# A change to a kernel

A Trainium2 kernel in Tile. Each change is traced through the code before it is run; then its result is given, and at the end why.

## The inputs

From the reference program:

~~~python
D_MODEL = 1024
BATCH = 1
SEQ = 256
DEPTH = 4
GRID_W = 64
CTX_LEN = 256
N_MIXERS = 3
EPS = 1e-6
NEG_INF = -1e30
ROPE_BASE = 10000.0
ADA_STD = 0.02
A_HEADS = 16
A_KV_HEADS = 4
A_HEAD_DIM = 64
A_WINDOW = 128
A_BLOCK = 128
A_WIDTH = A_HEADS * A_HEAD_DIM
A_KV_WIDTH = A_KV_HEADS * A_HEAD_DIM
A_IN = 2 * A_WIDTH + 2 * A_KV_WIDTH
B_HEADS = 8
B_NOPE = 128
B_ROPE = 64
B_VDIM = 128
B_Q_RANK = 256
B_KV_RANK = 128
B_BLOCK = 128
B_WIDTH = B_HEADS * B_VDIM
B_IN = B_Q_RANK + B_KV_RANK + B_ROPE + B_WIDTH
C_HEADS = 4
C_QK_DIM = 128
C_V_DIM = 256
C_QK_WIDTH = C_HEADS * C_QK_DIM
C_WIDTH = C_HEADS * C_V_DIM
C_CONV = 5
C_CHUNK = 128
C_IN = 2 * C_QK_WIDTH + 3 * C_WIDTH + 4 * C_HEADS
F_BIAS = 3.0
DEPTH_2 = 1
ATTN_HEADS = 8
ATTN_HD = 64
ATTN_WIDTH = ATTN_HEADS * ATTN_HD
DILATED_PATTERNS = ((128, 1), (512, 4), (2048, 16))
ATTN_BLOCK = 128
DN_HEADS = 4
DN_KD = 128
DN_VD = 128
DN_QK_WIDTH = DN_HEADS * DN_KD
DN_V_WIDTH = DN_HEADS * DN_VD
CONV_K = 4
DN_CHUNK = 64
def setup_inputs(seed=0):
    out = dict(first_inputs(seed))
    for name, value in second_inputs(seed + 1).items():
        if name != "x":
            out[name + "_2"] = value
    return out
def setup_inputs(seed=0):
    import zlib
    import numpy as np
    out = dict(_drawn_inputs(seed))
    spreads = {}
    factors = {'l0_sink': 8.0,
     'l1_g_qa': 3.266,
     'l3_sink': 8.0,
     'norm1_w_2': 4.444,
     'dt_bias_2': 4.01,
     'dn_norm_w_2': 7.798,
     'b_router_2': 64.0,
     'b1_2': 64.0,
     'b2_2': 64.0,
     'norm2_w_2': 8.0}
    for name, (base, spread) in spreads.items():
        noise = np.random.default_rng([zlib.crc32(name.encode()), seed]).standard_normal(out[name].shape)
        drawn = base * np.exp(spread * noise) if base else spread * noise
        out[name] = jnp.asarray(drawn.astype(out[name].dtype))
    for name, factor in factors.items():
        out[name] = (out[name] * factor).astype(out[name].dtype)
    return out
~~~

## The kernel

This version passes the check below. Parts that the changes do not touch are left out, as marked.

~~~python
from contextlib import ExitStack
import numpy as np
import concourse.bass as bass
import concourse.tile as tile
from concourse import mybir
from concourse._compat import with_exitstack
F32 = mybir.dt.float32
F32R = mybir.dt.float32r
BF16 = mybir.dt.bfloat16
I32 = mybir.dt.int32
AF = mybir.ActivationFunctionType
ALU = mybir.AluOpType
AX = mybir.AxisListType
PSUM = bass.MemoryType.PSUM
# ... lines 15 to 36 left out
def tile_model(ctx: ExitStack, tc: tile.TileContext, A, out):
    nc = tc.nc
    V, S, G, T = nc.vector, nc.scalar, nc.gpsimd, nc.tensor
    const = ctx.enter_context(tc.tile_pool(name="const", bufs=1))
    dram = ctx.enter_context(tc.tile_pool(name="dram", bufs=1, space=bass.MemoryType.DRAM))
    ph1 = ctx.enter_context(ExitStack())
    def right(name, bufs):
        return ph1.enter_context(tc.tile_pool(name=name, bufs=bufs, side="right"))
    hpool = ctx.enter_context(tc.tile_pool(name="hpool", bufs=4, side="right"))
# ... lines 46 to 52 left out
    ps = psst.enter_context(tc.tile_pool(name="ps", bufs=2, space=PSUM))
    split = ctx.enter_context(tc.tile_pool(name="split", bufs=SPLIT))
# ... lines 55 to 59 left out
    ident = cb[:, 0:128]
    selg = cb[:, 128:132]
# ... lines 62 to 68 left out
    slots = const.tile([128, 64], F32, name="slots")
# ... lines 70 to 82 left out
    def two_parts(hi, lo, src):
        S.activation(hi, src, AF.Copy)
        V.tensor_tensor(lo, src, hi, op=ALU.subtract)
    def wsplit(src, shape, pool=None, bufs=None, hl=None):
        r = load(src, shape)
        n = int(np.prod(shape))
        if hl is None:
            hl = (pool or split).tile([128, 2, 1024], F32R, name="wp", tag="w", bufs=bufs if pool else None)
        parts = [hl[:, j, 0:n] for j in range(2)]
        if len(shape) == 2:
            parts = [t.rearrange("p (a b) -> p a b", b=shape[1]) for t in parts]
# ... lines 94 to 99 left out
    def psum(tag, shape=(512,), rows=128, bufs=None):
        if len(shape) == 1:
            return ps.tile([rows, shape[0]], F32, name=tag, tag=tag, bufs=bufs)
        return ps.tile([rows, *shape], F32, name=tag, tag=tag, bufs=bufs)
    def mm(o, l, r, start=True, stop=True):
        return T.matmul(o, l, r, start=start, stop=stop)
    def evac(o, i):
        cnt[0] += 1
        if cnt[0] % 2:
            S.activation(o, i, AF.Copy)
        else:
            V.tensor_copy(o, i)
    def rstd(dst, ms, n, post=1.0):
# ... lines 113 to 122 left out
        S.activation(th, src, AF.Tanh, scale=0.5)
        th2 = small.tile([128, w], F32, name="silu_t2", tag="silu_t2")
        V.tensor_scalar(th2, th, 0.5, 0.5, ALU.mult, ALU.add)
        V.tensor_tensor(dst, th2, src, op=ALU.mult)
# ... lines 127 to 134 left out
    mods = {}
    def begin_mods(i):
        mods[i] = later(ada_layer, i) if i < 4 else later(ada_mixer if i == 4 else ada_experts)
# ... lines 138 to 144 left out
    def quarters(p, ls, chs, start, stop):
        def prod(g):
            return mm(p[32 * g:32 * g + 32, :], ls[g // 2], chs[g // 2][:, g % 2, :], start, stop)
        first = prod(2)
# ... lines 149 to 177 left out
        V.tensor_tensor(m, p, brow, op=ALU.add)
# ... lines 179 to 193 left out
    def halves(m, tag="th"):
        hl = [tmp.tile([128, 512], F32R, name="bc" + nm, tag=tag) for nm in "hl"]
# ... lines 196 to 201 left out
    def gate_bcast(m, nj, pool, tag, bufs=None, ptag="t"):
        gs = []
        parts = halves(m)
# ... lines 205 to 230 left out
        for hh in range(2):
            S.activation(hT[0][hh][:, :, t * 128:(t + 1) * 128], x[t][:, hh * 512:(hh + 1) * 512].rearrange("p (a b) -> p a b", b=128),
                         AF.Square, accum_out=ms[:, hh:hh + 1])
        r = small.tile([128, 1], F32, name="rs", tag="rs")
# ... lines 235 to 242 left out
        for hh in range(2):
# ... lines 244 to 260 left out
        sl = slice(t * 128, (t + 1) * 128)
# ... lines 262 to 280 left out
    def out_proj(wsrc, ozT, tts, gt, pool, after):
# ... lines 282 to 284 left out
        def prod(o, k, t, w):
            sl = slice(t * 128, (t + 1) * 128)
            mm3(o, [u[:, k, sl] for u in oz], [u[:, k % 2, :] for u in w], k == 0, k == 7)
# ... lines 288 to 317 left out
    def hand_on(i, n):
        nxt = mods[i]
# ... lines 320 to 328 left out
        S.activation(th, src, AF.Tanh, scale=0.5)
        V.scalar_tensor_tensor(dst, th, 1.0, src, ALU.add, ALU.mult)
    def rope(raw):
        b = tmp.tile([128, 256], F32, name="ropeb", tag="ropeb")
        for q in range(4):
            to, of = [slice(32 * j, 32 * j + 32) for j in (q, q ^ 1)]
# ... lines 335 to 338 left out
        V.tensor_tensor(b, b, ropeS, op=ALU.mult)
# ... lines 340 to 390 left out
        for hh in range(2):
# ... lines 392 to 405 left out
    def layer_a(i, need_ctx, hT):
        NQ = 512 if need_ctx else 256
        nj = 2 if need_ctx else 1
        with ExitStack() as st:
# ... lines 410 to 454 left out
            for t in range(8):
# ... lines 456 to 466 left out
                nm = small.tile([128, 8], F32, name="nm", tag="nm")
# ... lines 468 to 558 left out
    def layer_b(i, hT):
        scale = 192.0 ** -0.5
        with ExitStack() as st:
# ... lines 562 to 568 left out
            def parts(name, src, bufs=2):
                hl = [lp.tile([128, 512], F32R, name=name + nm, tag=name + nm, bufs=bufs) for nm in "hl"]
# ... lines 571 to 607 left out
            for part in range(2):
                w1 = [wsplit(A["l1_w_" + ("qa", "kv")[part]][c], (4, (256, 192)[part])) for c in range(2)]
# ... lines 610 to 620 left out
            for h in range(8):
# ... lines 622 to 652 left out
                nm = small.tile([128, 4], F32, name="nmb", tag="nm")
# ... lines 654 to 711 left out
    def layer_c(i, hT):
        with ExitStack() as st:
# ... lines 714 to 781 left out
            for d in range(2):
                rs = slice(32 * d, 32 * d + 32)
                last = 127 if d == 0 else 0
# ... lines 785 to 925 left out
    def mixer(hT):
        ring0 = ring_pool(0)
        with ExitStack() as st:
# ... lines 929 to 1104 left out
            for t in range(2):
                po = psum("o", (4, 128), bufs=1)
                for cc in range(2):
                    rs = slice(64 * cc, 64 * cc + 64)
                    first = t == 0 and cc == 0
# ... lines 1110 to 1144 left out
            for pr in range(4):
# ... lines 1146 to 1153 left out
                for hf in range(2):
                    h0 = 64 * hf
                    pT = lp.tile([128, 2, 256], F32, name="apT", tag="apT", bufs=2)
                    for t in range(2):
# ... lines 1158 to 1163 left out
                        nm = small.tile([128, 1], F32, name="anm", tag="anm")
                        V.tensor_scalar(nm, mx, -0.125, None, ALU.mult)
                        den = small.tile([128, 1], F32, name="aden", tag="aden")
                        S.activation(e[:, 0:w], e[:, 0:w], AF.Exp, scale=0.125, bias=nm, accum_out=den)
# ... lines 1168 to 1170 left out
                        for kb in range(t + 1):
                            T.transpose(tp[:, kb, :], e[:, kb * 128:(kb + 1) * 128], ident)
                        evac(pT[:, 0:t + 1, t * 128:(t + 1) * 128], tp[:, 0:t + 1, :])
                    pTs.append(pT)
                for hf in range(2):
                    vs = lambda kb: vat[:, kb, pr // 2, (2 * pr % 4 + hf) * 64:(2 * pr % 4 + hf + 1) * 64]
                    rs = slice(64 * hf, 64 * hf + 64)
                    mm(o[rs, 0:128], vs(0), pTs[hf][:, 0, 0:128])
                    mm(o[rs, 128:256], vs(0), pTs[hf][:, 0, 128:256], True, False)
                    mm(o[rs, 128:256], vs(1), pTs[hf][:, 1, 128:256], False, True)
                evac(mixT[0][:, pr, :], o)
            more_ring(split, SPLIT)
            gt = gate_bcast(mods[4][2], 1, tmp, "xn")
        rt["late"] = prepare()
# ... lines 1185 to 1188 left out
        last = hpool.tile([128, 2, 2, 512], F32, name="wlast", tag="w")
        for j in range(2):
            nc.sync.dma_start(last[:, j], A["w_out_2"][1, order[2 + j]])
            ws.append(last[:, j])
        more_ring(hpool, 1)
        for t, pieces in enumerate((((0, 512), (512, 512)), ((0, 512), (512, 256), (768, 256)))):
            ms = small.tile([128, 3], F32, name="ms", tag="ms")
            part = psum("o", (128,), bufs=1)
            lg = psum("ada", (32,), bufs=1)
            for j, (c0, n) in enumerate(pieces):
                y = psum("s" if t == 0 or j == 2 else "mm", (n,))
                for i, c in enumerate(order):
                    for q in range(2):
                        k = 2 * c + q
                        w = ws[4 * (c0 // 512) + i][:, q, c0 % 512:c0 % 512 + n]
                        last = mm(y, mixT[k // 4][:, k % 4, t * 128:(t + 1) * 128], w, i + q == 0, i + q == 4)
                if j == 2:
                    rt["y"] = last
                sl = slice(c0, c0 + n)
# ... lines 1208 to 1211 left out
                logits(t, c0 // 128, n // 128, part, lg)
# ... lines 1213 to 1231 left out
    w1s, w2s = {}, {}
    order = [(e + j, c) for e in range(-1, 32) for j, cs in ((1, range(8)), (0, range(8, 12))) for c in cs if 0 <= e + j < 32]
    def ring_pool(i):
        return ctx.enter_context(tc.tile_pool(name=f"ring{i}", bufs=RING[i], reuse_waits="tile"))
    def more_ring(pool, n):
        rings.extend([pool] * n)
        for _ in range(n):
# ... lines 1239 to 1241 left out
    def wload(at=[0]):
        e, c = order[at[0]]
        t = rings[at[0] % (SPLIT + sum(RING) + 4)].tile([128, 2048], F32, name="w", tag="w")
        at[0] += 1
        if c < 8:
            nc.sync.dma_start(t, A["w1_2"][e, c * 128:(c + 1) * 128, :])
            w1s.setdefault(e, []).append(t)
        else:
            c -= 8
            if e < 31:
                t = t.rearrange("p (a b) -> p a b", b=1024)
                nc.sync.dma_start(t, A["w2_2"][e, c * 256:(c + 1) * 256, :].rearrange("(a p) d -> p a d", p=128))
            else:
                t = t.rearrange("p (a b) -> p a b", b=512)
                src = A["w2_2"][e, c % 2 * 512:c % 2 * 512 + 512, c // 2 * 512:c // 2 * 512 + 512].rearrange("(a p) d -> p a d", p=128)
                step = 2 if c == 3 else 4
# ... lines 1258 to 1267 stand in the diff
            b1f = x[2 + j][0:96].rearrange("p (a b) -> p a b", b=512)
            nc.sync.dma_start(b1f, A["b1_2"][:, 2 * j:2 * j + 2])
            b1fs.append(b1f)
    def prepare():
        late = rt["pool"] = ctx.enter_context(tc.tile_pool(name="late", bufs=1))
        b1p = late.tile([96, 4, 512], BF16, name="b1p")
        sel = late.tile([96, 32], BF16, name="sel")
        for p in range(3):
            rs = slice(32 * p, 32 * p + 32)
            S.activation(sel[rs], ident[rs, rs], AF.Copy)
        for g in range(0, 4, 2):
            b1f = b1fs[g // 2]
            S.activation(b1p[:, g:g + 2], b1f, AF.Copy)
            for p in (1, 2, 2):
                rs = slice(32 * p, 32 * p + 32)
                V.tensor_tensor(b1f[rs], b1f[rs], b1p[rs, g:g + 2], op=ALU.subtract)
                S.activation(b1p[rs, g:g + 2], b1f[rs], AF.Copy)
        b2 = late.tile([128, 256], F32, name="b2")
        nc.sync.dma_start(b2, A["b2_2"])
# ... lines 1287 to 1297 stand in the diff
        rt["cM"] = tmp.tile([128, 256], F32, name="cM", tag="ropeb")
        nc.sync.dma_start(rt["cM"], A["cM"])
        w = tmp.tile([128, 256], F32, name="wr", tag="ropeb")
        nc.sync.dma_start(w, A["w_router_2"])
        w = rt["wr"] = w.rearrange("p (a b) -> p a b", b=32)
        for nm in ("pos", "gate"):
            rt[nm] = const.tile([128, 2, 32], F32, name=nm)
# ... lines 1305 to 1309 left out
        for q in range(4):
            rs = slice(32 * q, 32 * q + 32)
            S.activation(rt["id4"][rs], ident[rs, rs], AF.Copy)
        a, b = mods[5][0:2]
        p = psum("ada", (32,), bufs=1)
        for k in range(8):
            mm(p, b[:, k].to_broadcast([128, 128]), w[:, k], k == 0, k == 7)
        V.tensor_tensor(rt["zb"][:, 1], p, smc("brouter"), op=ALU.add)
        V.tensor_tensor(w, w, a.to_broadcast([128, 8, 32]), op=ALU.mult)
    def normed(t, ms):
        h = x[2 + t]
        r = small.tile([128, 1], F32, name="rs", tag="rs")
# ... lines 1322 to 1326 left out
    def modulate(dst, src, ks):
        a, b = mods[5][0:2]
        for i, k in enumerate(ks):
            if k % 2:
                S.activation(dst[:, i, :], src[:, i, :], AF.Identity, scale=a[:, k], bias=b[:, k])
            else:
                V.tensor_scalar(dst[:, i, :], src[:, i, :], a[:, k], b[:, k], ALU.mult, ALU.add)
    def logits(t, k0, n, part, lg):
        tp = psum("t", (4, 128))[:, 0:n]
        for q in range(n):
            T.transpose(tp[:, q, :], x[t][:, (k0 + q) * 128:(k0 + q + 1) * 128], ident)
        f = tmp.tile([128, 4, 128], F32, name="xT", tag="rows", bufs=2)[:, 0:n]
        last = k0 + n == 8
        for q in range(0, n, 2):
            evac(f[:, q:q + 2], tp[:, q:q + 2])
        ahead = 8 if t == 0 else 6
        for q in range(n):
            k = k0 + q
            if k < ahead:
                mm(part[32 * (k % 4):32 * (k % 4) + 32], rt["wr"][:, k, :], f[:, q, :], k < 4, k + 4 >= ahead)
            else:
                rt["last"] = mm(lg, f[:, q, :], rt["wr"][:, k, :], False, k == 7)
            if k == ahead - 1:
                s = tmp.tile([128, 512], F32, name="rows", tag="rows", bufs=2)[:, 0:128]
                evac(s, part)
                mm(lg, s, rt["id4"], True, t == 0)
    def choose(t, p, r):
        l, gr, eq, rk, sel = [rt[nm][:, t] for nm in ("lg", "gr", "eq", "rk", "sel")]
# ... lines 1355 to 1360 left out
        V.tensor_scalar(eq, l, top[:, 3:4], None, ALU.is_equal)
        V.reduce_sum(left, gr, axis=AX.X)
# ... lines 1363 to 1365 left out
        V.tensor_tensor(sel, gr, eq, op=ALU.add)
        rt["top"][t] = top
    def gates(t):
        l, gr, sel = [rt[nm][:, t] for nm in ("lg", "gr", "sel")]
        left = small.tile([128, 1], F32, name="left", tag="left")
        nmx = small.tile([128, 1], F32, name="nmx", tag="nmx")
        V.tensor_scalar(nmx, rt["top"][t][:, 0:1], -1.0, None, ALU.mult)
        S.activation(gr, l, AF.Exp, bias=nmx)
        V.tensor_tensor(gr, gr, sel, op=ALU.mult)
        V.reduce_sum(left, gr, axis=AX.X)
# ... lines 1376 to 1400 stand in the diff
        pos, sel = rt["pos"], rt["sel"]
        tri, one = rt["cM"][:, 0:128], rt["cM"][:, 128:256]
        p = rtile(0) if t else psum("t", (32,))
        mm(p, tri, sel[:, t], True, t == 0)
        if t:
            mm(p, one, sel[:, 0], False, True)
        V.scalar_tensor_tensor(pos[:, t], p, 1.0, sel[:, t], ALU.add, ALU.mult)
        V.tensor_scalar(pos[:, t], pos[:, t], -1.0, None, ALU.add)
        if t == 0:
            rt["P"] = new_P()
        for j in range(2):
            V.tensor_scalar(rt["P"][:, t, slices(j)], slots, pos[:, t, j:j + 1], None, ALU.is_equal)
    def gather_first(t, k0=0, k1=8):
        if t == k0 == 0:
            rt["px"] = [u().rearrange("p (a b) -> p a b", b=128)[:, 0:2] for u in (gtile, gtile, ytile, ytile)]
        for k in range(k0, k1):
            mm(rt["px"][k // 2][:, k % 2], xc[:, t, k * 128:(k + 1) * 128], rt["P"][:, t], t == 0 and k % 2 == 0, t == 1 and k % 2 == 1)
    def route():
        one, sel = rt["cM"][:, 128:256], rt["sel"]
        rt["pe"] = ctx.enter_context(tc.tile_pool(name="pe", bufs=1, space=PSUM, reuse_waits="tile"))
        with tc.issue_after(rt["y"].ins):
# ... lines 1422 to 1428 stand in the diff
            mm(p, one, sel[:, u], u == 0, u == 1)
        num = const.tile([1, 32], I32, name="num")
        V.tensor_copy(num, p[0:1, :])
        rt["hg"] = new_hg(0)
        gather_first(1)
        x0 = rt["x0"] = rt["pool"].tile([128, 8, 128], F32, name="xq", tag="xq")
# ... lines 1435 to 1437 left out
        return rt["pos"], rt["gate"], num
    def experts(pos, gate, num):
        h = xc
        with ExitStack() as st:
            ep = st.enter_context(tc.tile_pool(name="ep", bufs=1, side="right", reuse_waits="tile"))
# ... lines 1443 to 1461 stand in the diff
                        py = ytile()
                        for c in range(2):
                            mm(py[:, 256 * c:256 * c + 256], gT[:, 2 * hh + c], b2)
                        sl = slice(hh * 512, (hh + 1) * 512)
                        w = ep.tile([128, 512], F32, name="gm", tag="gm")
                        V.tensor_tensor(w, py, g2f[:, sl], op=ALU.mult)
                        V.tensor_tensor(y[:, t, sl], y[:, t, sl], w, op=ALU.add)
            def onehots(P, e, s0=0):
                for t in range(2):
                    at = pos[:, t, e:e + 1]
                    if s0:
                        ats = ep.tile([128, 1], F32, name="ats", tag="ats")
                        V.tensor_scalar(ats, at, -float(s0), None, ALU.add)
                        at = ats
                    V.tensor_scalar(P[:, t], slots, at, None, ALU.is_equal)
            def gather(P, n, dst, ks, ps=None):
                w, first = n * 64, None
                step = min(512 // w, ks[1] - ks[0])
                for k0 in range(ks[0], ks[1], step):
                    p = (gtile() if ps is None else ps).rearrange("p (a b) -> p a b", b=w)
                    for t in range(2):
                        for k in range(k0, k0 + step):
                            i = mm(p[:, k - k0, :], h[:, t, k * 128:(k + 1) * 128], P[:, t, :], t == 0 and k == k0, t == 1 and k == k0 + step - 1)
# ... lines 1485 to 1502 stand in the diff
            def announce(after, label):
                with tc.issue_after(after.ins):
                    tc.mark_branch_hint_location(label, "LikelyTaken", [mybir.EngineType.PE])
# ... lines 1506 to 1512 stand in the diff
            def swiglu(gate, up, um, rs=slice(0, 128)):
                gm = ep.tile([128, 512], F32, name="gm", tag="gm")[rs]
                V.tensor_scalar(gm, gate, 7.0, None, ALU.min)
                S.activation(um, gm, AF.Sigmoid, scale=1.702)
                V.tensor_tensor(gm, gm, um, op=ALU.mult)
                V.tensor_scalar(um, up, -7.0, 7.0, ALU.max, ALU.min)
                V.scalar_tensor_tensor(um, um, 1.0, gm, ALU.add, ALU.mult)
            def act_T(um):
                tp = gtile()
                aT = ep.tile([128, 4, 128], F32, name="aT", tag="aT")
                for q in range(4):
# ... lines 1524 to 1550 stand in the diff
            aT1 = xs1[:, 0:4]
            gT1 = xs1[:, 4:8].rearrange("p a b -> p (a b)")
            def half(g):
                return slice(64 * g, 64 * g + 64)
            def gather_more(e, j, ps):
                P1 = new_P1()
                onehots(P1, e, 64 * j)
                return gather(P1, 1, xs1, (0, 8), ps)
            def up_more(e, hgs, g, k0=0, k1=8):
# ... lines 1560 to 1599 stand in the diff
                if part == 0:
                    Pq[q] = new_P()
                    for j in range(2):
                        onehots(Pq[q][:, :, slices(j)], 2 * q + j)
                    xq[q] = (ep if q % 2 else rt["pool"]).tile([128, 8, 128], F32, name="xq", tag="xq")
                gather(Pq[q], 2, xq[q], (4 * part, 4 * part + 4))
# ... lines 1606 to 1683 stand in the diff
                while len(w1s.get(e, ())) < 8:
                    wload()
# ... lines 1686 to 1720 stand in the diff
            rs = [few[:, 4 + t:5 + t] for t in range(2)]
            def squares(t, hh):
                dump = ep.tile([128, 512], F32, name="fdump", tag="gm")
                S.activation(dump, y[:, t, hh * 512:(hh + 1) * 512], AF.Square, accum_out=ms[t][:, hh:hh + 1])
                if hh == 1:
                    rstd2(rs[t], ms[t])
            def times_fn(t):
# ... lines 1728 to 1768 stand in the diff
                for hh in (1, 0):
                    sl = slice(hh * 512, (hh + 1) * 512)
                    if hh:
                        V.scalar_tensor_tensor(y[:, t, sl], y[:, t, sl], r, fn[:, sl], ALU.mult, ALU.mult)
                    else:
# ... lines 1774 to 1783 left out
def _consts():
    f = np.float32
    ident = np.eye(128, dtype=f)
# ... lines 1787 to 1790 left out
    ropeC = np.cos(ang)[:, idx].T.astype(f)
    ropeS = np.sin(ang)[:, idx].T.astype(f)
    ropeS[np.arange(128) % 64 < 32] *= -1
    selg = np.zeros((128, 4), f)
    for b in range(2):
        for j in range(2):
            selg[32 * b + j, 2 * b + j] = 1.0
            selg[32 * (b + 2) + j, 2 * b + j] = 1.0
    consts = np.concatenate([ident, selg], axis=1)
# ... lines 1800 to 1818 left out
    return {"consts": consts, "crope": crope, "maskA": maskA, "cC": cC, "cH": cH,
            "cM": np.concatenate([1 - ge, np.ones((128, 128), f)], axis=1),
            "slots": np.broadcast_to(np.arange(64).astype(f), (128, 64))}
def _layout(inp):
# ... lines 1823 to 1827 left out
    def put(name, a):
        o, w = SM[name]
        s[:, o:o + w] = a
    def cols(v):
        return v.reshape(-1, 128).T
    def rep(v):
        return np.broadcast_to(v.reshape(1, -1), (128, v.size))
    put("c", inp["c"].reshape(128, 8))
    put("cc", inp["c_ctx"].reshape(128, 8))
    put("c2", inp["c_2"].reshape(128, 8))
    for i in range(4):
        put(f"gpre{i}", cols(inp[f"l{i}_g_pre"]))
    order = np.array(HEAD).reshape(-1)
    for i in (0, 3):
        put(f"sink{i}", rep(inp[f"l{i}_sink"][order]))
    put("gqa", cols(inp["l1_g_qa"]))
    put("gkva", cols(inp["l1_g_kva"]))
    put("conv", inp["l2_conv"].reshape(5, 8, 128).transpose(2, 1, 0).reshape(128, 40))
    put("bgate", rep(inp["l2_b_gate"]))
    put("ghead", cols(inp["l2_g_head"]))
    put("norm1", cols(inp["norm1_w_2"][0]))
    put("norm2", cols(inp["norm2_w_2"][0]))
    put("convw", inp["conv_w_2"][0].reshape(4, 12, 128).transpose(2, 1, 0).reshape(128, 48))
    put("alog", rep(inp["A_log_2"][0]))
    put("dtb", rep(inp["dt_bias_2"][0]))
    put("dnw", cols(inp["dn_norm_w_2"][0]))
    put("brouter", rep(inp["b_router_2"][0]))
# ... lines 1855 to 1867 left out
    for hh in range(2):
# ... lines 1869 to 1943 left out
~~~

## The check

Each version is built for the chip and then run in the instruction-level simulator with its race detector on. The run must end, and the outputs must be finite and agree with the reference within bounds. A version can fail by a data race, a semaphore race, a deadlock, NaN or inf, wrong values, a read of memory that it has not written, or a refusal by the build. The simulator fills memory that was never written with NaN and refuses most reads of bytes that still belong to an earlier tile. Tile gives a tile its slot at its first write; tiles of one tag take their slots in the order in which the code first writes them, while other ready work may be reordered; a deadlock over slots is found when the kernel is built.

## Change 1, to the kernel above

~~~diff
--- before.py
+++ after.py
@@ -1258,10 +1258,10 @@
                 for a in range(0, 4, step):
                     nc.sync.dma_start(t[:, a:a + step], src[:, a:a + step])
             w2s.setdefault(e, []).append(t)
-    def w2_tile(e, kk, hh):
+    def w2_tile(e, kk, c):
         if e < 31:
-            return w2s[e][kk // 2][:, kk % 2, hh * 512:(hh + 1) * 512]
-        return w2s[e][2 * hh + kk // 4][:, kk % 4, :]
+            return w2s[e][kk // 2][:, kk % 2, c * 256:(c + 1) * 256]
+        return w2s[e][2 * (c // 2) + kk // 4][:, kk % 4, c % 2 * 256:c % 2 * 256 + 256]
     rt = {}
     def load_b1():
         for j in range(2):
@@ -1287,11 +1287,13 @@
         return b1p, sel, b2
     def rtile(g, n=32):
         return rt["pe"].tile([128, 512], F32, name=f"hg{g}", tag=f"hg{g}")[:, 0:n]
-    def gate_halves():
-        g2 = rt["g2"] = rt["pool"].tile([128, 512], F32, name="g2")
-        p = rtile(1, 512)
-        for b in range(2):
-            mm(p[64 * b:64 * b + 64], selg[:, 2 * b:2 * b + 1].to_broadcast([128, 64]), mods[5][2])
+    def quarter(c):
+        return slice(32 * c, 32 * c + 32)
+    def gate_quarters():
+        g2 = rt["g2"] = rt["pool"].tile([128, 256], F32, name="g2")
+        p = rtile(1, 256)
+        for c in range(4):
+            mm(p[quarter(c)], selg[:, 2 * (c // 2):2 * (c // 2) + 1].to_broadcast([128, 32]), mods[5][2][:, 256 * (c % 2):256 * (c % 2) + 256])
         evac(g2, p)
     b1fs = []
     def begin_route():
@@ -1376,25 +1378,24 @@
         V.reciprocal(left, left)
         V.tensor_scalar(rt["gate"][:, t], gr, left, None, ALU.mult)
     def new_P():
-        return rt["pool"].tile([128, 2, 128], F32, name="P2", tag="P2")
+        return rt["pool"].tile([128, 2, 128], F32, name="P2", tag="P2", bufs=2)
     def slices(j):
         return slice(64 * j, 64 * j + 64)
     def block(hg, b):
-        if len(hg.shape) == 2:
-            return hg[32 * b:32 * b + 32, :], 32
-        return hg[64 * (b % 2):64 * (b % 2) + 64, b // 2, :], 64
+        return hg[quarter(b)]
     def bias(e, hg):
         for b in range(4):
-            o, n = block(hg, b)
             r = 4 * (e % 8) + b
-            i = mm(o, rt["late"][1][:, r:r + 1].to_broadcast([96, n]), rt["late"][0][:, e // 8], True, False)
+            i = mm(block(hg, b), rt["late"][1][:, r:r + 1].to_broadcast([96, 32]), rt["late"][0][:, e // 8], True, False)
         return i
     def gtile():
         return rt["pe"].tile([128, 512], F32, name="g", tag="g", bufs=2)
     def ytile():
         return rt["pe"].tile([128, 512], F32, name="py", tag="py", bufs=2)
+    def htile():
+        return rt["pe"].tile([128, 512], F32, name="hg", tag="hg", bufs=2)
     def new_hg(e):
-        hg = rt["pe"].tile([128, 2, 512], F32, name="hg", tag="hg")
+        hg = htile()
         bias(e, hg)
         return hg
     def places(t):
@@ -1422,7 +1423,7 @@
             gather_first(0, 0, 4)
         with tc.issue_after(rt["last"].ins):
             gather_first(0, 4)
-            gate_halves()
+            gate_quarters()
         places(1)
         p = rtile(1)
         for u in range(2):
@@ -1443,19 +1444,20 @@
             pe = rt["pe"]
             y = xl
             (b1p, sel, b2), g2 = rt["late"], rt["g2"]
-            def add_b2():
-                g2f = ep.tile([128, 1024], F32, name="g2f", tag="yeh")
-                tmps = ep.tile([128, 1024], F32, name="tmps", tag="yel")
+            def add_b2(room):
+                g2f = room[:, 0:2].rearrange("p a b -> p (a b)")
+                gT = room[:, 2].rearrange("p (a b) -> p a b", b=128)
+                g4 = xs1.rearrange("p a b -> p (a b)").rearrange("p (a b) -> p a b", b=128)
                 for b in range(2):
                     p = gtile()
-                    mm(p, ident[:, 64 * b:64 * b + 1].to_broadcast([128, 128]), g2)
+                    for c in (2 * b, 2 * b + 1):
+                        mm(p[:, 256 * (c % 2):256 * (c % 2) + 256], ident[:, 32 * c:32 * c + 1].to_broadcast([128, 128]), g2)
                     evac(g2f[:, b * 512:(b + 1) * 512], p)
-                g4, gT = [tmps[:, 512 * i:512 * i + 512].rearrange("p (a b) -> p a b", b=128) for i in range(2)]
                 V.memset(g4, 0.0)
                 for t in range(2):
                     tp = gtile()
                     for c in range(4):
-                        V.tensor_copy(g4[:, c, 32 * c:32 * c + 32], gate[:, t])
+                        V.tensor_copy(g4[:, c, quarter(c)], gate[:, t])
                         T.transpose(tp[:, c * 128:(c + 1) * 128], g4[:, c], ident)
                     evac(gT.rearrange("p a b -> p (a b)"), tp)
                     for hh in range(2):
@@ -1485,18 +1487,22 @@
                             first = first or i
                     modulate(dst[:, k0:k0 + step, :], p, range(k0, k0 + step))
                 return first
-            def transposed(P, dst):
+            def four(o, P, t, s0, r, start=True, stop=True):
+                for c in range(4):
+                    mm(o[quarter(c)], P[:, t, s0:s0 + 32], r, start, stop)
+            def transposed(P, starts, dst):
                 p = gtile()
-                for t in range(2):
-                    T.transpose(p[:, t * 128:(t + 1) * 128], P[:, t], ident)
-                evac(dst, p[:, 0:256])
+                for j, s0 in enumerate(starts):
+                    for t in range(2):
+                        four(p[:, 256 * j + 128 * t:256 * j + 128 * t + 128], P, t, s0, ident)
+                evac(dst, p[:, 0:256 * len(starts)])
             def slot_gates(P, e, gs):
                 p = gtile()
                 for j in range(2):
-                    for t in range(2):
-                        for hh in range(2):
-                            mm(p[64 * hh:64 * hh + 64, j:1 + j], P[:, t, slices(j)], gate[:, t, e + j:e + j + 1], t == 0, t == 1)
-                V.tensor_copy(gs, p[:, 0:2])
+                    for g in range(2):
+                        for t in range(2):
+                            four(p[:, 2 * j + g:2 * j + g + 1], P, t, 64 * j + 32 * g, gate[:, t, e + j:e + j + 1], t == 0, t == 1)
+                V.tensor_copy(gs, p[:, 0:4])
             conds, umss = {}, [ep.tile([128, 3, 512], F32, name=f"ums{i}", tag=f"ums{i}") for i in range(2)]
             def count(e):
                 conds[e] = nc.values_load(num[0:1, e:e + 1], min_val=0, max_val=256)
@@ -1506,7 +1512,7 @@
             def up_proj(w1, hg, xs, k0=0, k1=8):
                 for k in range(k0, k1):
                     for b in range(4):
-                        i = mm(block(hg, b)[0], xs[:, k, :], w1[k][:, b * 512:(b + 1) * 512], False, k == 7)
+                        i = mm(block(hg, b), xs[:, k, :], w1[k][:, b * 512:(b + 1) * 512], False, k == 7)
                         if k == k0 and b == 0:
                             first = i
                 return first
@@ -1524,27 +1530,25 @@
                     T.transpose(tp[:, q * 128:(q + 1) * 128], um[:, q * 128:(q + 1) * 128], ident)
                 evac(aT.rearrange("p a b -> p (a b)"), tp)
                 return aT
-            def down_proj(aT, e, gs, take):
-                p = ytile()
+            def down_proj(p, aT, e, c0=0, cs=range(4)):
+                first = None
                 for kk in range(8):
-                    for hh in range(2):
-                        i = T.matmul(p[64 * hh:64 * hh + 64, :], aT[:, kk % 4, 64 * (kk // 4):64 * (kk // 4) + 64],
-                                     w2_tile(e, kk, hh), start=kk == 0, stop=kk == 7)
-                        if kk == hh == 0:
-                            announce(i, f"down{e}")
-                for hh in range(2):
-                    sl = slice(hh * 512, (hh + 1) * 512)
-                    rs = slice(64 * hh, 64 * hh + 64)
-                    take(sl, p[rs, :], gs[rs], g2[rs])
-                return i
-            def scatter(gT, ye):
+                    for c in cs:
+                        i = mm(p[quarter(c)], aT[:, kk % 4, c0 + 32 * (kk // 4):c0 + 32 * (kk // 4) + 32], w2_tile(e, kk, c), kk == 0, kk == 7)
+                        first = first or i
+                return first, i
+            def take_in(c, p):
+                cols = y[:, :, 256 * c:256 * c + 256]
+                return V.tensor_tensor(cols, cols, p.rearrange("p (a b) -> p a b", b=256), op=ALU.add)
+            def scatter(gTs, yes):
+                ps = [ytile() for _ in range(2)] + [gtile() for _ in range(2)]
                 for t in range(2):
-                    for hh in range(2):
-                        sl = slice(hh * 512, (hh + 1) * 512)
-                        py = ytile()
-                        for i, part in enumerate(ye):
-                            mm(py, gT[:, t * 128:(t + 1) * 128], part[:, sl], i == 0, i == len(ye) - 1)
-                        V.tensor_tensor(y[:, t, sl], y[:, t, sl], py, op=ALU.add)
+                    for j in range(2):
+                        for i, part in enumerate(yes):
+                            for c in range(4):
+                                mm(ps[c][:, 256 * t:256 * t + 256], gTs[quarter(c), j, 128 * t:128 * t + 128], part[quarter(c), j], i + j == 0, i + j == 2)
+                for c in range(4):
+                    take_in(c, ps[c])
             def new_P1():
                 return ep.tile([128, 512], F32, name="P1", tag="gm")[:, 0:128].rearrange("p (a b) -> p a b", b=64)
             xs1 = ep.tile([128, 8, 64], F32, name="xs1")
@@ -1560,40 +1564,37 @@
                 if k0 == 0:
                     bias(e, hgs[g])
                 return up_proj(w1s[e], hgs[g], xs1[:, :, 32 * g:32 * g + 32], k0, k1)
-            def act_more(hgs, g, um):
-                swiglu(hgs[g][0:64], hgs[g][64:128], um[half(g)], half(g))
+            def act_more(hgs, g, um, to=None):
+                rs = half(g if to is None else to)
+                swiglu(hgs[g][0:64], hgs[g][64:128], um[rs], rs)
+            def sum_more(P, s0, p, gs, bks):
+                tp = bks[0]
+                for t in range(2):
+                    four(tp[:, t * 128:(t + 1) * 128], P, t, s0, ident)
+                evac(gT1, tp[:, 0:256])
+                ye1 = ep.tile([128, 512], F32, name="ye1", tag="gm")[:, 0:256]
+                if gs is None:
+                    V.tensor_tensor(ye1, p, g2, op=ALU.mult)
+                else:
+                    V.scalar_tensor_tensor(ye1, p, gs, g2, ALU.mult, ALU.mult)
+                for c in range(4):
+                    to = bks[c % len(bks)]
+                    for t in range(2):
+                        mm(to[:, 256 * t:256 * t + 256], gT1[quarter(c), 128 * t:128 * t + 128], ye1[quarter(c)])
+                    take_in(c, to)
             def down_more(e, j, g, um, ps):
                 tp = ps[0]
                 for q in range(4):
                     T.transpose(tp[:, q * 64:(q + 1) * 64], um[half(g), q * 128:(q + 1) * 128], ident[half(g), half(g)])
                 evac(aT1.rearrange("p a b -> p (a b)"), tp[:, 0:256])
-                p = ps[1]
-                for kk in range(8):
-                    for hh in range(2):
-                        r = 64 * hh + 32 * (kk % 2)
-                        i = mm(p[r:r + 32, :], aT1[:, kk % 4, 32 * (kk // 4):32 * (kk // 4) + 32],
-                               w2_tile(e, kk, hh), kk < 2, kk > 5)
-                        if kk == hh == 0:
-                            first = i
+                p = ps[1][:, 0:256]
+                first, _ = down_proj(p, aT1, e)
                 P1 = new_P1()
                 for t in range(2):
                     at = ep.tile([128, 1], F32, name="ats", tag="ats")
                     V.tensor_scalar(at, pos[:, t, e:e + 1], -float(64 * j + 32 * g), None, ALU.add)
-                    for i in range(2):
-                        V.tensor_scalar(P1[:, t, 32 * i:32 * i + 32], slots[:, 0:32], at, gate[:, t, e:e + 1], ALU.is_equal, ALU.mult)
-                tp = ps[0]
-                for t in range(2):
-                    for hh in range(2):
-                        mm(tp[half(hh), t * 128:(t + 1) * 128], P1[:, t], ident)
-                evac(gT1, tp[:, 0:256])
-                ye1 = ep.tile([128, 512], F32, name="ye1", tag="gm")
-                V.tensor_tensor(ye1, p, g2, op=ALU.mult)
-                for t in range(2):
-                    for hh in range(2):
-                        sl = slice(hh * 512, (hh + 1) * 512)
-                        py = ps[hh]
-                        mm(py, gT1[half(hh), t * 128:(t + 1) * 128], ye1[half(hh)])
-                        V.tensor_tensor(y[:, t, sl], y[:, t, sl], py, op=ALU.add)
+                    V.tensor_scalar(P1[:, t, 0:32], slots[:, 0:32], at, gate[:, t, e:e + 1], ALU.is_equal, ALU.mult)
+                sum_more(P1, 0, p, None, ps)
                 return first
             xq, gTs, Pq = {0: rt["x0"]}, {}, {0: rt["P"]}
             def prep(q, part):
@@ -1606,78 +1607,76 @@
                 if part == 1:
                     prepare_sum(q)
             def prepare_sum(q):
-                gs = ep.tile([128, 2], F32, name="gsq", tag="gsq", bufs=2)
+                gs = ep.tile([128, 4], F32, name="gsq", tag="gsq", bufs=2)
                 slot_gates(Pq[q], 2 * q, gs)
-                gTs[q] = (twice(30, F32R) if q == 15 else new_gT(F32R), gs)
-                if q < 15:
-                    transposed(Pq[q], gTs[q][0])
-            def new_gT(dt):
-                return ep.tile([128, 256], dt, name="gTq", tag="gTq", bufs=2)
-            def twice(e, dt):
-                P = new_P()
-                for j in range(2):
-                    onehots(P[:, :, slices(j)], e)
-                gT = new_gT(dt)
-                transposed(P, gT)
-                return gT
+                gT = ep.tile([128, 2, 256], F32R, name="gTq", tag="gTq", bufs=2)
+                gTs[q] = (gT, gs)
+                transposed(Pq[q], (0, 64), gT.rearrange("p a b -> p (a b)"))
             yes = {}
             def down(e, aT):
-                last = e == 30
-                if e % 2 == 0:
-                    yes[e // 2] = [ep.tile([128, 1024], F32R, name=f"ye{nm}", tag=f"ye{nm}") for nm in ("h" if last else "hl")]
-                ys = yes[e // 2]
+                j = e % 2
+                if j == 0:
+                    yes[e // 2] = [ep.tile([128, 2, 256], F32R, name=f"ye{nm}", tag=f"ye{nm}") for nm in "hl"]
                 gs = gTs[e // 2][1]
-                to = slices(e % 2)
-                def take(sl, p, gs, g2):
-                    w = ep.tile([128, 512], F32, name="gm", tag="gm")[to]
-                    V.scalar_tensor_tensor(w, p, gs, g2, ALU.mult, ALU.mult)
-                    two_parts(ys[0][to, sl], ys[0][64:128, sl] if last else ys[1][to, sl], w)
                 while len(w2s.get(e, ())) < 4:
                     wload()
-                return down_proj(aT, e, gs[:, e % 2:e % 2 + 1], take)
+                p = ytile()[:, 0:256]
+                _, last = down_proj(p, aT, e)
+                w = ep.tile([128, 512], F32, name="gm", tag="gm")[:, 0:256]
+                V.scalar_tensor_tensor(w, p, gs[:, 2 * j:2 * j + 1], g2, ALU.mult, ALU.mult)
+                two_parts(*[u[:, j] for u in yes[e // 2]], w)
+                return last
             def banks():
                 return [pe.tile([128, 512], F32, name=f"hg{g}", tag=f"hg{g}") for g in range(2)]
-            def down_others(e, hg=None):
+            def down_others(e, aT, hg=None):
                 n, ums, ps = conds[e], umss[e % 2], banks()
-                with tc.If(n > 64, label=f"down{e}"):
-                    if hg is not None:
-                        mm(hg[:, 0, 0:1], ident, ident[:, 0:1])
-                    announce(down_more(e, 1, 0, ums[:, 0], ps), f"down{e}.1")
-                    with tc.If(n > 96, label=f"down{e}.1"):
-                        announce(down_more(e, 1, 1, ums[:, 0], ps), f"down{e}.2")
-                        with tc.If(n > 128, label=f"down{e}.2"):
-                            for j in (2, 3):
-                                for g in range(2):
-                                    down_more(e, j, g, ums[:, j - 1], ps)
+                with tc.If(n > 32, label=f"down{e}"):
+                    p = ps[1][:, 0:256]
+                    announce(down_proj(p, aT, e, 64)[0], f"down{e}.1")
+                    bks = ps if hg is None else [ps[0], hg, ps[1]]
+                    j = e % 2
+                    sum_more(Pq[e // 2], 64 * j + 32, p, gTs[e // 2][1][:, 2 * j + 1:2 * j + 2], bks)
+                    with tc.If(n > 64, label=f"down{e}.1"):
+                        announce(down_more(e, 1, 0, ums[:, 0], ps), f"down{e}.2")
+                        with tc.If(n > 96, label=f"down{e}.2"):
+                            announce(down_more(e, 1, 1, ums[:, 0], ps), f"down{e}.3")
+                            with tc.If(n > 128, label=f"down{e}.3"):
+                                for j in (2, 3):
+                                    for g in range(2):
+                                        down_more(e, j, g, ums[:, j - 1], ps)
             def up_others(e):
                 n, ums, ps = conds[e], umss[e % 2], banks()
-                with tc.If(n > 64, label=f"up{e}"):
-                    announce(gather_more(e, 1, ps[1]), f"up{e}.1")
-                    up_more(e, ps, 0)
-                    act_more(ps, 0, ums[:, 0])
-                    with tc.If(n > 96, label=f"up{e}.1"):
-                        announce(up_more(e, ps, 1), f"up{e}.2")
-                        act_more(ps, 1, ums[:, 0])
-                        with tc.If(n > 128, label=f"up{e}.2"):
-                            for j in (2, 3):
-                                gather_more(e, j, ps[1])
-                                for g in range(2):
-                                    up_more(e, ps, g)
-                                    act_more(ps, g, ums[:, j - 1])
-            def prepare_end():
-                fr = ep.tile([1, 1024], F32, name="fr", tag="yeh")
+                with tc.If(n > 32, label=f"up{e}"):
+                    announce(bias(e, ps[0]), f"up{e}.1")
+                    up_proj(w1s[e], ps[0], xq[e // 2][:, :, 64 * (e % 2) + 32:64 * (e % 2) + 64])
+                    act_more(ps, 0, um, 1)
+                    with tc.If(n > 64, label=f"up{e}.1"):
+                        announce(gather_more(e, 1, ps[1]), f"up{e}.2")
+                        up_more(e, ps, 0)
+                        act_more(ps, 0, ums[:, 0])
+                        with tc.If(n > 96, label=f"up{e}.2"):
+                            announce(up_more(e, ps, 1), f"up{e}.3")
+                            act_more(ps, 1, ums[:, 0])
+                            with tc.If(n > 128, label=f"up{e}.3"):
+                                for j in (2, 3):
+                                    gather_more(e, j, ps[1])
+                                    for g in range(2):
+                                        up_more(e, ps, g)
+                                        act_more(ps, g, ums[:, j - 1])
+            def prepare_end(room):
+                fr = room[0:1, 0:2].rearrange("p a b -> p (a b)")
                 nc.sync.dma_start(fr, A["fnorm"])
-                g2f = ep.tile([128, 1024], F32, name="g2f", tag="yel")
                 fn = rt["pool"].tile([128, 1024], F32, name="fn", tag="xq")
                 for hh in range(2):
                     sl = slice(hh * 512, (hh + 1) * 512)
                     p = gtile()
-                    mm(p, ident[:, 64 * hh:64 * hh + 1].to_broadcast([128, 128]), g2)
-                    evac(g2f[:, sl], p)
-                    p = gtile()
                     mm(p, ident[0:1, 0:1].to_broadcast([1, 128]), fr[:, sl])
                     S.activation(fn[:, sl], p, AF.Copy, scale=32.0)
-                return g2f, twice(31, F32), fn
+                gT = ep.tile([128, 512], F32, name="gTq", tag="gTq", bufs=2)[:, 0:256]
+                transposed(Pq[15], (64,), gT)
+                return gT, fn
+            um = ep.tile([128, 512], F32, name="um")
+            V.memset(um[64:128], 0.0)
             nxt = rt["hg"]
             for e in range(32):
                 hg = nxt
@@ -1686,35 +1685,31 @@
                 if e == 0:
                     count(0)
                 up_others(e)
-                up_proj(w1s[e], hg, xq[e // 2][:, :, slices(e % 2)])
+                i = up_proj(w1s[e], hg, xq[e // 2][:, :, 64 * (e % 2):64 * (e % 2) + 32])
+                if e:
+                    announce(i, f"down{e - 1}")
                 if e == 0:
                     prepare_sum(0)
-                um = ep.tile([128, 512], F32, name="um", tag="um")
-                swiglu(hg[:, 0], hg[:, 1], um)
-                def between():
-                    if e < 30:
-                        prep(e // 2 + 1, e % 2)
-                    return act_T(um)
-                nxt = pe.tile([128, 2, 512], F32, name="hg", tag="hg") if e < 31 else None
-                if e == 0:
-                    aT = between()
-                else:
-                    last = down(e - 1, aT)
-                    with tc.issue_after(last.ins):
-                        aT = between()
-                    down_others(e - 1, nxt)
+                act_more([hg], 0, um)
+                nxt = htile() if e < 31 else None
+                if e:
+                    down(e - 1, aT)
+                    down_others(e - 1, aT, nxt)
                 if e < 31:
                     count(e + 1)
                     announce(bias(e + 1, nxt), f"up{e + 1}")
+                aT = act_T(um)
+                if e < 30:
+                    prep(e // 2 + 1, e % 2)
                 if e:
                     if e % 2 == 0:
                         scatter(gTs.pop(e // 2 - 1)[0], yes.pop(e // 2 - 1))
                     if e == 20:
-                        add_b2()
+                        add_b2(umss[1])
                     if e == 30:
-                        ends = prepare_end()
-            g30, gs = gTs.pop(15)
-            g2f, gT, fn = ends
+                        ends = prepare_end(umss[1])
+            g30, gs = gTs[15]
+            gT, fn = ends
             few = ep.tile([128, 8], F32, name="few")
             ms = [few[:, 2 * t:2 * t + 2] for t in range(2)]
             yn = ep.tile([128, 2, 512], F32, name="yn", tag="xq")
@@ -1728,41 +1723,39 @@
                 V.tensor_tensor(yn[:, t], y[:, t, 0:512], fn[:, 0:512], op=ALU.mult)
             while len(w2s.get(31, ())) < 4:
                 wload()
-            def prod(hh, kks, p):
-                for kk in kks:
-                    i = mm(p[half(kk % 2), :], aT[:, kk % 4, half(kk // 4)], w2_tile(31, kk, hh), kk < 2, kk > 5)
-                return i.ins
-            def finish(hh, ts):
-                sl = slice(hh * 512, (hh + 1) * 512)
-                for t in ts:
-                    mm(sums[2 * hh + t], gT[:, t * 128:(t + 1) * 128], yl[:, hh], False, True)
-                    i = V.tensor_tensor(y[:, t, sl], y[:, t, sl], sums[2 * hh + t], op=ALU.add)
-                    if hh == 1:
-                        squares(t, 1)
-                return i.ins
-            ps = [ytile() for _ in range(2)]
-            prod(0, range(8), ps[0])
-            hg = rt["pe"].tile([128, 2, 512], F32, name="hg", tag="hg")
-            sums = [hg[:, 0], hg[:, 1], gtile(), gtile()]
-            (ye,) = yes.pop(15)
-            for i in range(4):
-                mm(sums[i], g30[:, i % 2 * 128:i % 2 * 128 + 128], ye[:, i // 2 * 512:i // 2 * 512 + 512], True, False)
-            yl = ep.tile([128, 2, 512], F32, name="yl", tag="yeh")
-            V.scalar_tensor_tensor(yl[:, 0], ps[0], gs[:, 1:2], g2f[:, 0:512], ALU.mult, ALU.mult)
-            i = prod(1, range(4), ps[1])
-            with tc.issue_after(i):
-                tc.mark_branch_hint_location("down31", "LikelyTaken", [mybir.EngineType.PE])
-            with tc.issue_after(i):
-                finish(0, (0,))
-            with tc.issue_after(prod(1, range(4, 8), ps[1])):
-                finish(0, (1,))
-            down_others(31)
-            i = V.scalar_tensor_tensor(yl[:, 1], ps[1], gs[:, 1:2], g2f[:, 512:1024], ALU.mult, ALU.mult)
+            p = ytile()[:, 0:256]
+            def take(hh):
+                return V.scalar_tensor_tensor(yl[half(hh)], p[half(hh)], gs[half(hh), 2:3], g2[half(hh)], ALU.mult, ALU.mult)
+            def finish(c):
+                for t in range(2):
+                    mm(sums[c][:, 256 * t:256 * t + 256], gT[quarter(c), t * 128:(t + 1) * 128], yl[quarter(c)], False, t == 1)
+                return take_in(c, sums[c]).ins
+            yl = ep.tile([128, 256], F32, name="yl")
+            down_proj(p, aT, 31, 0, (0, 1))
+            sums = [htile() for _ in range(2)] + [gtile() for _ in range(2)]
+            ye = yes.pop(15)
+            for t in range(2):
+                for i, part in enumerate(ye):
+                    for c in range(4):
+                        mm(sums[c][:, 256 * t:256 * t + 256], g30[quarter(c), 0, t * 128:(t + 1) * 128], part[quarter(c), 0], i + t == 0, False)
+            take(0)
+            i, last = down_proj(p, aT, 31, 0, (2, 3))
+            announce(i, "down31")
+            with tc.issue_after(i.ins):
+                finish(0)
+            with tc.issue_after(last.ins):
+                finish(1)
+            down_others(31, aT)
+            i = take(1)
             with tc.issue_after(i.ins):
                 for t in range(2):
                     squares(t, 0)
                 times_fn(0)
-            with tc.issue_after(finish(1, range(2))):
+            finish(2)
+            i = finish(3)
+            for t in range(2):
+                squares(t, 1)
+            with tc.issue_after(i):
                 times_fn(1)
             for t in range(2):
                 r = rs[t]
~~~

### Trace

1. The diff, hunk by hunk.
- `w2_tile`: returns 256 columns instead of 512.
- `gate_quarters`: g2 is [128,256], written through `rtile(1, 256)`.
- `new_P`: tag P2, bufs=2. `block` uses quarters. Tag hg has two one-bank buffers.
- `add_b2(room)`: uses `umss[1]` and xs1.
- `four`, `transposed`, `slot_gates`: gs is [128,4].
- `down_proj`, `take_in`, `scatter`: four column quarters, four banks.
- `sum_more`, `down_more`: shared tail for slots from 32.
- `prepare_sum`, `down`: gTq is [128,2,256], yeh/yel are [128,2,256].
- `down_others`, `up_others`: new outer condition `n > 32`.
- `prepare_end(room)`, one fixed `um`, reordered loop and a new ending.

2. Do the PSUM banks fit? Tags hg0 and hg1 take 2, g 2, py 2, and hg 2 × one bank. The sum is 8. Before, hg was one two-bank tile, so the total is unchanged.

3. Is g2 consistent? Row block c holds `mods[5][2][:, 256 * (c % 2):...]`, selected by `selg[:, 2 * (c // 2)...]`. So c=3 selects the second half, columns 256 to 511, which are model columns 768 to 1023. `down_proj` writes `p[quarter(c)]` from `w2_tile(e, kk, c)`, columns 256c. For e=31, c=3: tile 2·1 + kk//4, columns 256 to 511 of it, again 768 to 1023. These agree.

4. Does the up projection land where the transposes expect it? `xq[...][64 * (e % 2) : +32]` gives 32 slots, and `block` writes rows 32b. Rows 0 to 63 are gate columns 0-511 and 512-1023, and rows 64 to 127 are up. `act_more([hg], 0, um)` fills um rows 0 to 63, and `act_more(ps, 0, um, 1)` fills rows 64 to 127 with slots 32 to 63. `down_proj` reads aT columns `c0+32*(kk//4)`: c0=0 gives 0 or 32, c0=64 gives 64 or 96. Correct for both.

5. Could `act_T` read unwritten um rows when n ≤ 32? `V.memset(um[64:128], 0.0)` runs before the loop. Later experts may see old finite rows, which only `down_proj(..., 64)` under n > 32 consumes, and the same condition rewrites them.

6. Life of aT. Trip e calls `down(e - 1, aT)` and `down_others(e - 1, aT, nxt)` before `aT = act_T(um)`. Trip 0 has no down. After trip 31, aT is expert 31's. One slot suffices, since every old reader precedes the new write in code.

7. Life of P. `prep(q,0)` runs in trip 2q-2, after `down_others(2q-3)`, whose P is number q-2. P number q-1 remains live. Two slots are enough: trip 0 makes P1 beside P0, and trip 2 makes P2 after `down_others(1)` used P0. In trip 28 P15 takes P13's slot, and trip 31 and the end read P15.

8. gs and gTq. `prepare_sum(q)` comes in trip 2q-1. gs q-2 was last read in trip 2q-2, as was gT q-2 by scatter. In trip 30, scatter pops 14 before `prepare_end` allocates a gTq, while 15 lives. `gTs[15]` is now indexed rather than popped, so `down_others(31)` finds its gs. No slot cycle appears.

9. yeh/yel: `down(e)` for even e allocates in trip e+1. The previous pair was scattered in trip e. For q=15 only `[:, 0]` is written, and the ending reads `part[quarter(c), 0]`. No unwritten half is read.

10. Accumulation flags in scatter. For t=0, (j,i)=(0,0) starts and (1,1) stops by `i + j == 2`. Then t=1 starts in the same bank. The Trainium skill's PSUM page says a start clears bits over bank × quadrant, not data, and the t=0 group is already complete. Harmless. Different row tiles c write different banks `ps[c]`, which answers that page's warning on row tiles.

11. `sum_more` with three banks: c=0 and c=3 both go to `ps[0]`, from row tiles 0 and 3. Can they overlap? `take_in(0)` reads `ps[0]` on Vector after c=0's matmuls, and the c=3 write needs that read finished. So it closes. `hg` receives c=1 and is restarted by `bias(e + 1, nxt)` with start True in all four quadrants. `ps[1]` held p, and `ye1` has consumed it before c=2.

12. P1 is written only at `P1[:, t, 0:32]`, and `four(..., s0=0)` reads exactly 32 columns. The ye1 tile shares tag gm with P1. Its first write follows the `four` reads in code. Slots subtract 64j+32g, the gate is folded into P1, and gs None uses the plain product with g2. On the n > 32 path P has s0=64j+32 and gs column 2j+1, which `slot_gates` writes at `2 * j + g`, g=1.

13. Borrowed rooms. Trip 20: `down_others(19)` has finished reading `umss[1]` and xs1 in code order, and `up_others(21)` rewrites later. `g4` covers all 512 xs1 elements and is memset; b2 products keep their indexing. g2f takes row 32c for each quarter, two 256-column matmuls per bank. Trip 30: `fr` in `umss[1]` is read within `prepare_end`, before trip 31 writes. fn takes rt pool's xq, last held by xq[14], dead after trip 29.

14. Space: late gains 1024 bytes for P2 and loses 1024 in g2. ep loses 4096 in ye, gains 2048 in gTq and 1024 in yl. Growth is absent.

15. Ending flags. For sums[c], (t=0,i=0) starts. The t=1 columns begin with start False, but their bits were cleared by that start and overwrite, then the lo part adds. `finish` adds gT × yl with stop at t=1. sums[c] is only ever written from row tile c. The banks (hg 2, g 2, one py) are distinct from hg0/hg1 used by `down_others(31)`.

16. `take(0)` reads p quadrants 0 and 1 while `down_proj(..., (2, 3))` writes quadrants 2 and 3 of that bank. Either the two are serialized, or they touch different quadrants, which the PSUM page allows. Could serialization form a cycle? take(0) depends only on the first `down_proj`; finish(0) is issued after the first matmul of the second. No backward edge exists.

17. Final sums: squares(t,0) and `times_fn(0)` are traced after `down_others(31)` and finish(0), finish(1), so columns 0 to 511 are complete. squares(t,1) follows `finish(3)`, and hh==1 computes rstd after both columns of ms. `gs[half(hh), 2:3]` is expert 31's j=1, g=0. Right column.

18. Operand legality. Row tiles start at 0/32/64/96 with matching lhsT and rhs partitions, and outputs at 32c. The TensorE page allows those. F32R pairs stay F32R on both sides with a 128-partition output. Hints: each `down{e}` is announced once, from trip e+1's first up matmul or, for 31, from the ending; `.1` to `.3` match their nested labels. `finish` returns `.ins`, used directly.

19. Weighing. No fault was followed to a failure. The riskiest new access is the c=1 write into `hg` inside the conditional and c=3's reuse of `ps[0]`; `take_in(c, to)` and the restarting `bias(e + 1, nxt)` close them. What remains is unseen builder behaviour on K=32 F32R row tiles. The version is expected to pass.

Verdict before the run: it passes the check (chance of passing: 80 in 100).

### Result

The version passed the check. It also gave the right result on a Trainium2 chip.

## Why change 1 passed

A near version failed with a data race:

~~~text
PsumBankConflict: PSUM bank conflict (core 0): PE WRITE(hg0_13660) and the earlier PE WRITE(hg0_13660) both use PSUM bank 5, partitions 0-31, and nothing orders them: the earlier instruction is PE instruction #6832 and engine PE is only synchronized with PE instructions through #6831. PSUM collision: two Tensor Engine matmuls from different row tiles (stationary operands at SBUF partitions 0 and 32, tiling mode 32x128) write the same PSUM bank quadrant (partitions 0-127 and 0-127) without ordering. The PE array runs different row tiles of one tiling mode concurrently; on trn2 this is NRT error 1004 (PSUM_COLLISION) at 4 or more fp32 columns per matmul and silently wrong sums at 1-2 columns.
[cut]
~~~

From that version to this one (the hunks that bear on the fault; one other is left out):

~~~diff
--- before.py
+++ after.py
@@ -1538,24 +1538,16 @@
                         first = first or i
                 return first, i
-            def spread_out(t, gT, parts, put):
-                for c in (0, 2, 1, 3):
-                    for i, part in enumerate(parts):
-                        mm(put(c), gT[quarter(c), 128 * t:128 * t + 128], part[quarter(c)], i == 0, i == len(parts) - 1)
-            def column(banks):
-                return lambda c: banks[c // 2][:, 256 * (c % 2):256 * (c % 2) + 256]
-            def add_to(t, banks):
-                for hh in range(2):
-                    sl = slice(hh * 512, (hh + 1) * 512)
-                    V.tensor_tensor(y[:, t, sl], y[:, t, sl], banks[hh], op=ALU.add)
+            def take_in(c, p):
+                cols = y[:, :, 256 * c:256 * c + 256]
+                return V.tensor_tensor(cols, cols, p.rearrange("p (a b) -> p a b", b=256), op=ALU.add)
             def scatter(gTs, yes):
+                ps = [ytile() for _ in range(2)] + [gtile() for _ in range(2)]
                 for t in range(2):
-                    ps = [ytile() for _ in range(2)]
-                    put = column(ps)
-                    for cs in ((0, 2), (1, 3)):
-                        for j in range(2):
-                            for i, part in enumerate(yes):
-                                for c in cs:
-                                    mm(put(c), gTs[quarter(c), j, 128 * t:128 * t + 128], part[quarter(c), j], i + j == 0, i + j == 2)
-                    add_to(t, ps)
+                    for j in range(2):
+                        for i, part in enumerate(yes):
+                            for c in range(4):
+                                mm(ps[c][:, 256 * t:256 * t + 256], gTs[quarter(c), j, 128 * t:128 * t + 128], part[quarter(c), j], i + j == 0, i + j == 2)
+                for c in range(4):
+                    take_in(c, ps[c])
             def new_P1():
                 return ep.tile([128, 512], F32, name="P1", tag="gm")[:, 0:128].rearrange("p (a b) -> p a b", b=64)
@@ -1586,8 +1578,9 @@
                 else:
                     V.scalar_tensor_tensor(ye1, p, gs, g2, ALU.mult, ALU.mult)
-                for t in range(2):
-                    ps = bks[2 * t:2 * t + 2]
-                    spread_out(t, gT1, [ye1], column(ps))
-                    add_to(t, ps)
+                for c in range(4):
+                    to = bks[c % len(bks)]
+                    for t in range(2):
+                        mm(to[:, 256 * t:256 * t + 256], gT1[quarter(c), 128 * t:128 * t + 128], ye1[quarter(c)])
+                    take_in(c, to)
             def down_more(e, j, g, um, ps):
                 tp = ps[0]
@@ -1602,5 +1595,5 @@
                     V.tensor_scalar(at, pos[:, t, e:e + 1], -float(64 * j + 32 * g), None, ALU.add)
                     V.tensor_scalar(P1[:, t, 0:32], slots[:, 0:32], at, gate[:, t, e:e + 1], ALU.is_equal, ALU.mult)
-                sum_more(P1, 0, p, None, [ps[0], ps[1], ps[0], ps[1]])
+                sum_more(P1, 0, p, None, ps)
                 return first
             xq, gTs, Pq = {0: rt["x0"]}, {}, {0: rt["P"]}
@@ -1641,6 +1634,5 @@
                     p = ps[1][:, 0:256]
                     announce(down_proj(p, aT, e, 64)[0], f"down{e}.1")
-                    bks = [ps[0], ps[1] if hg is None else hg]
-                    bks += [ps[0] if hg is None else ps[1], ps[1] if hg is None else ps[0]]
+                    bks = ps if hg is None else [ps[0], hg, ps[1]]
                     j = e % 2
                     sum_more(Pq[e // 2], 64 * j + 32, p, gTs[e // 2][1][:, 2 * j + 1:2 * j + 2], bks)
@@ -1735,29 +1727,23 @@
             def take(hh):
                 return V.scalar_tensor_tensor(yl[half(hh)], p[half(hh)], gs[half(hh), 2:3], g2[half(hh)], ALU.mult, ALU.mult)
-            def finish(hh, ts):
-                sl = slice(hh * 512, (hh + 1) * 512)
-                for t in ts:
-                    for c in (2 * hh, 2 * hh + 1):
-                        mm(put[t](c), gT[quarter(c), t * 128:(t + 1) * 128], yl[quarter(c)], False, True)
-                    i = V.tensor_tensor(y[:, t, sl], y[:, t, sl], sums[t][hh], op=ALU.add)
-                    if hh == 1:
-                        squares(t, 1)
-                return i.ins
+            def finish(c):
+                for t in range(2):
+                    mm(sums[c][:, 256 * t:256 * t + 256], gT[quarter(c), t * 128:(t + 1) * 128], yl[quarter(c)], False, t == 1)
+                return take_in(c, sums[c]).ins
             yl = ep.tile([128, 256], F32, name="yl")
             down_proj(p, aT, 31, 0, (0, 1))
-            sums = [[htile() for _ in range(2)], [gtile() for _ in range(2)]]
-            put = [column(u) for u in sums]
+            sums = [htile() for _ in range(2)] + [gtile() for _ in range(2)]
             ye = yes.pop(15)
             for t in range(2):
-                for c in (0, 2, 1, 3):
-                    for i, part in enumerate(ye):
-                        mm(put[t](c), g30[quarter(c), 0, t * 128:(t + 1) * 128], part[quarter(c), 0], i == 0 and c % 2 == 0, False)
+                for i, part in enumerate(ye):
+                    for c in range(4):
+                        mm(sums[c][:, 256 * t:256 * t + 256], g30[quarter(c), 0, t * 128:(t + 1) * 128], part[quarter(c), 0], i + t == 0, False)
             take(0)
             i, last = down_proj(p, aT, 31, 0, (2, 3))
             announce(i, "down31")
             with tc.issue_after(i.ins):
-                finish(0, (0,))
+                finish(0)
             with tc.issue_after(last.ins):
-                finish(0, (1,))
+                finish(1)
             down_others(31, aT)
             i = take(1)
~~~

The easiest place to break is a PSUM bank receiving matmuls from different 32-row tiles. Each K=32 product in `sum_more` reads `gT1[quarter(c), ...]`, so its row tile is c, and its output spans all 128 partitions.

In the near version, `column` put c=0 and c=1 in one bank (`banks[c // 2]`). The order `(0, 2, 1, 3)` left no read between those two writes. The message reports this on `hg0`, bank 5, with stationary operands at partitions 0 and 32. The pair is likely the c=0 and c=1 products of `sum_more`; which call made them is not named.

The passing version writes `to = bks[c % len(bks)]` and runs `take_in(c, to)` before the bank comes round again. With three banks, c=0 and c=3 share `ps[0]`. With two banks, c=0 and c=2 share one, and c=1 and c=3 the other. The later matmul must wait for Vector's read, which waited for the earlier matmul. `scatter` and the ending need no such wait between row tiles: `ps[c]` and `sums[c]` each serve one.

The deciding rule, that row tiles of one tiling mode run concurrently and may not write one bank quadrant unordered, stands in the message and on the Trainium skill's PSUM page.

The trace in hindsight. The forecast was right. Step 11 decided it, with steps 10 and 15 covering `scatter` and the ending. Step 11 worked only the three-bank list. The two-bank lists in `down_more` and `down_others(31, aT)` were not traced, though `take_in(c, to)` closes them the same way. The doubt in step 19 about "K=32 F32R row tiles" is settled by the result: the build accepted them, and the chip gave the right result.

To carry over. When a contraction is split into 32-row tiles, list for each PSUM bank which row tiles write it. Where two write the same quadrant, find what orders the second write after the first: here the read by another engine.
